# A change to a kernel

A Trainium2 kernel in raw Bass. Each change is traced through the code before it is run; then its result is given, and at the end why.

## The inputs

From the reference program:

~~~python
D_MODEL = 1024
BATCH = 1
SEQ = 512
DEPTH = 2
N_A_LAYERS = DEPTH // 2
N_B_LAYERS = DEPTH - N_A_LAYERS
SSM_GROUP = 16
SSM_GROUPS = D_MODEL // SSM_GROUP
SSM_STATE = 64
SSM_CHUNK = 128
DT_MIN = 1e-3
DT_MAX = 1e-1
HEAD_DIM = 64
N_HEADS = D_MODEL // HEAD_DIM
N_KV_HEADS = N_HEADS // 4
GQA_GROUP = N_HEADS // N_KV_HEADS
WINDOW = 128
ATTN_BLOCK = 128
ROPE_THETA = 500000.0
ROT_DIM = HEAD_DIM // 4
D_FF = 4 * D_MODEL
PLE_DIM = 256
RMS_EPS = 1e-6
NEG_INF = -1e30
RET_HEADS = 8
RET_DK = 64
RET_DV = 128
RET_CHUNK = 128
CONV_W = 1024
CONV_K = 3
MLA_HEADS = 8
MLA_NOPE = 128
MLA_ROPE = 64
MLA_DV = 128
Q_LORA = 384
KV_LORA = 256
ROPE_BASE = 10000.0
EPS = 1e-6
N_EVEN = (DEPTH + 1) // 2
N_ODD = DEPTH // 2
RET_QK = RET_HEADS * RET_DK
RET_V = RET_HEADS * RET_DV
EVEN_SPLITS = (RET_QK, RET_QK, RET_V, RET_V, CONV_W, CONV_W, CONV_W, CONV_W)
EVEN_IN = sum(EVEN_SPLITS)
EVEN_MIX = RET_V + CONV_W
MLA_QK = MLA_NOPE + MLA_ROPE
MLA_V = MLA_HEADS * MLA_DV
def setup_inputs(seed=0):
    out = dict(first_inputs(seed))
    for name, value in second_inputs(seed + 1).items():
        if name != "x":
            out[name + "_2"] = value
    return out
def setup_inputs(seed=0):
    import zlib
    import numpy as np
    out = dict(_drawn_inputs(seed))
    spreads = {}
    factors = {'norm_mix': 3.442,
     'ssm_lambda_re': 8.0,
     'kv_norm': 5.161,
     'attn_sinks': 3.323,
     'norm_ple': 8.0,
     'post_norm_2': 2.852,
     'even_conv_b_2': 8.0,
     'ret_gn_2': 5.016,
     'q_a_norm_2': 8.0,
     'kv_a_norm_2': 4.708}
    for name, (base, spread) in spreads.items():
        noise = np.random.default_rng([zlib.crc32(name.encode()), seed]).standard_normal(out[name].shape)
        drawn = base * np.exp(spread * noise) if base else spread * noise
        out[name] = __import__('jax').numpy.asarray(drawn.astype(out[name].dtype))
    for name, factor in factors.items():
        out[name] = (out[name] * factor).astype(out[name].dtype)
    return out
~~~

## The kernel

This version passes the check below. Parts that the changes do not touch are left out, as marked.

~~~python
from contextlib import ExitStack
import numpy as np
import concourse.bass as bass
from concourse import mybir
F32 = mybir.dt.float32
FR = mybir.dt.float32r
I32 = mybir.dt.int32
ALU = mybir.AluOpType
ACT = mybir.ActivationFunctionType
AX_X = mybir.AxisListType.X
P = 128
TOK = 512
D = 1024
KT = D // P
# ... lines 15 to 18 left out
NEG = -1e30
GR, GH, NST = 64, 16, 64
ST = P // GH
NC = TOK // ST
SG = 8
NSL = GR // SG
# ... lines 25 to 32 left out
RING = 4
SLOTS = 4
SLOTS1 = 6
LEAD = RING - 1
# ... lines 37 to 45 stand in the diff
N_OUT = {"eout": 8}
S0, SEG0, OUT0, NSTR, SEGS = {}, {}, {}, {}, {}
_s = _g = _o = 0
for _name, _n, _k in PHASES:
    S0[_name], SEG0[_name], OUT0[_name], NSTR[_name], SEGS[_name] = _s, _g, _o, _n, _k
    _s, _g, _o = _s + _n, _g + _n * _k, _o + N_OUT.get(_name, _n * _k)
NS = _s
assert NS % RING == 0
# ... lines 54 to 60 stand in the diff
CC = {}
# ... lines 62 to 82 left out
        self.eng, self.sem, self.n, self.at = eng, sem, 0, None
# ... lines 84 to 90 left out
        self.at, self.first = (i, per), self.n
# ... lines 92 to 94 left out
def program(nc, a):
    with ExitStack() as top:
        def sem(name):
            return top.enter_context(nc.semaphore(name))
        def area(stack, name, shape, dt=F32):
            return stack.enter_context(nc.sbuf_tensor(name, shape, dt))
        ps = top.enter_context(nc.psum_tensor("ps", [P, 8, 512], F32))
        NRM, SX, SY, SZ = 4, 5, 6, 7
        QB = (SZ, NRM)
        raw = area(top, "raw", [P, RING, D])
        cst = area(top, "cst", [P, NCC])
        gp = area(top, "gp", [P, NGC])
        with ExitStack() as s5:
# ... lines 108 to 115 left out
            swap2 = area(s5, "swap2", [P, 2, 512])
# ... lines 117 to 139 left out
            E2 = area(s5, "E2", [P, SG, P])
# ... lines 141 to 148 stand in the diff
        ev = area(main, "ev", [P, 2, TOK])
        sg = area(main, "sg", [P, TOK])
        sq = area(main, "sq", [P, TOK])
        acc = area(main, "acc", [P, TOK])
# ... lines 153 to 155 left out
        def pair(stack, name, tiles=KT):
            X[name] = (area(stack, name + "h", [P, tiles, TOK], FR), area(stack, name + "l", [P, tiles, TOK], FR))
        pair(main, "A")
        with ExitStack() as st:
            pair(st, "C")
            with ExitStack() as st2:
                pair(st2, "B")
                ple = area(st2, "ple", [P, KT, TOK])
# ... lines 164 to 186 left out
        with ExitStack() as st2:
            area(st2, "pad_c2", [P, 2 * KT * TOK])
            area(st2, "pad_b2", [P, 3 * KT * TOK + 1048])
            part = area(st2, "part", [P, 2, TOK])
# ... lines 191 to 206 left out
        lo_ready = sem("lo_ready")
        seg_done = sem("seg_done")
        evac = sem("evac")
        x_hi = sem("x_hi")
        x_lo = sem("x_lo")
# ... lines 212 to 227 left out
        vt_done = sem("vt_done")
# ... lines 229 to 235 stand in the diff
        tabs, ang, sq_x, ss_x, ss_ps, std_x, u_ready = (sem(n) for n in ("tabs", "ang", "sq_x", "ss_x", "ss_ps", "std_x", "u_ready"))
        c_ready = sem("c_ready")
        tn_ready, ang_made, ang_round = sem("tn_ready"), sem("ang_made"), sem("ang_round")
        u_gain, turns, w_ready = sem("u_gain"), sem("turns"), sem("w_ready")
# ... lines 240 to 246 stand in the diff
        sc_ps, sc_out, p_ready, pt_ps, pt_ready, o_ps, o_out = (sem(n) for n in ("sc_ps", "sc_out", "p_ready", "pt_ps", "pt_ready", "o_ps", "o_out"))
# ... lines 248 to 259 left out
        PAIRS = U1 // 2
# ... lines 261 to 267 stand in the diff
            shape = list(x.shape)
# ... lines 269 to 272 left out
        def matrices(eng, ch, out, tr, pw, pi, first, x, z, gs, op):
# ... lines 274 to 285 left out
        def toeplitz(eng, half, lags):
            eng.wait_ge(kst_ready, half + 1)
            eng.wait_ge(t_zero, 1)
            for t in lags:
# ... lines 290 to 295 stand in the diff
            return (G2[:, :, :], ET[:, :, :], E2[:, :, :], bt[:, :].rearrange("p (g n) -> p g n", g=SG))[sl % 4]
# ... lines 297 to 312 left out
        def _(sp):
# ... lines 314 to 318 left out
            sp.dma_start(u[:, :, :], a["xch"]).then_inc(in_x, 16)
# ... lines 320 to 326 stand in the diff
                    sp.dma_start(dst[64 * b:64 * b + 64, :], src[64 - 64 * b:128 - 64 * b, :]).then_inc(done, 16)
            for sl in range(NSL):
                sp.wait_ge(v_sb, sl + 1)
# ... lines 330 to 335 stand in the diff
                change_over(zsw, z2, zp)
# ... lines 337 to 354 stand in the diff
                    sp.wait_ge(rope_done, n - 1)
                for b in (0, 64):
                    for lo, hi in ((b, b + d), (b + d, b)):
                        sp.dma_start(part[lo:lo + d, n % 2, :], src[hi:hi + d, :]).then_inc(part_in[n % 2], 16)
            LAG = RING + LEAD
            def swaps_behind(t):
# ... lines 361 to 369 left out
                elif t == S0["even"] + KT + 3:
# ... lines 371 to 373 left out
            def single_strips(first, last):
                for i in range(first, last):
# ... lines 376 to 388 stand in the diff
            with sp.Fori(E1, NS // RING) as i:
                for r in range(RING):
                    next_strip(i, r)
# ... lines 392 to 399 left out
        def _(pool):
# ... lines 401 to 407 left out
            pool.wait_ge(e_ready, 1)
            clear(9, 2 * ST).then_inc(t_zero, 1)
            def low_strip(i, r):
                pool.wait_ge(hi_ready, RING * i + r + 1)
                for part in range(4):
                    cc = slice(part * D // 4, (part + 1) * D // 4)
                    last = nc.gpsimd.tensor_tensor(wlo[:, r, cc], raw[:, r, cc], whi[:, r, cc].bitcast(F32), ALU.subtract)
# ... lines 415 to 421 stand in the diff
                low_strip(0, r)
            I2, R2 = divmod(S0["q"] + 2, RING)
            with pool.Fori(1, I2) as i:
# ... lines 425 to 441 left out
        def _(act):
# ... lines 443 to 446 left out
            def split_strip(t, seg, slot=None, turn=None):
# ... lines 448 to 450 left out
                if not isinstance(seg, int) or seg > 0:
                    act.wait_ge(seg_done, seg)
                nc.scalar.activation(whi[:, slot, :], raw[:, slot, :], ACT.Copy).then_inc(hi_ready, 1)
            def ahead(name, l):
                t = S0[name] + l + LEAD
                if t < NS:
                    split_strip(t, SEG0[name] + SEGS[name] * l)
# ... lines 458 to 465 left out
            def high(dst, m, src, scale=None):
                if scale is None:
                    nc.scalar.activation(X[dst][0][:, m, :], src, ACT.Copy).then_inc(x_hi, 1)
                else:
                    nc.scalar.activation(X[dst][0][:, m, :], src, ACT.Copy, scale=scale).then_inc(x_hi, 1)
                xs[0] += 1
# ... lines 472 to 501 left out
            def sums(sl):
# ... lines 503 to 505 left out
                nc.scalar.copy(vsb[:, :], ps[:, SX, :]).then_inc(v_sb, 1)
# ... lines 507 to 514 left out
            def transposed(sl):
                for half in range(2):
                    act.wait_ge(et_ps, 2 * sl + half + 1)
                    nc.scalar.copy(ET[:, 4 * half:4 * half + 4, :], ps[:, 2 + half, :].rearrange("p (g n) -> p g n", g=4)).then_inc(et_sb, 1)
            def kernel_part(b):
                act.wait_ge(e_used, NSL // 2 * (b + 1))
                nc.scalar.copy(kst[:, b, :, :].rearrange("p h g -> p g h"), by_group(ps[:, b, :])).then_inc(k_out, 1)
# ... lines 522 to 527 stand in the diff
            angles(0, 0, GQ)
# ... lines 529 to 534 left out
            rotations(0)
# ... lines 536 to 541 stand in the diff
                    rounded(1)
                if sl == 1:
                    gains(3)
                if sl == 3:
                    angles(3, GQ // 2, GQ)
# ... lines 547 to 552 stand in the diff
                    gains(2)
# ... lines 554 to 568 left out
                if sl == NSL - 1:
                    act.wait_ge(e_ready, NSL)
                    flatten(1)
                    kernel_part(1)
                if sl == NSL - 2:
                    act.wait_ge(s_ready, 2)
# ... lines 575 to 582 left out
            def feature_highs(pair):
                act.wait_ge(yt_ps, pair + 1)
                nc.scalar.activation(X["B"][0][:, 2 * pair:2 * pair + 2, :].rearrange("p m (c t) -> p m c t", t=ST), features(pair), ACT.Copy).then_inc(x_hi, 2)
                xs[0] += 2
            toeplitz(act, 1, range(ST // 2))
            act.wait_ge(s_ready, NSL)
            gelu(0)
            gelu(1)
# ... lines 591 to 599 stand in the diff
            gelu(4)
            gelu(5)
            feature_highs(1)
# ... lines 603 to 617 stand in the diff
                answer(nc.scalar.activation(sg[:, :], ps[:, o % RING, :], ACT.Sigmoid))
                asked()
                high("A", m, h[:, m, :], gain("mlp0", m))
                answer(nc.scalar.activation(sq[:, :], h[:, m, :], ACT.Square))
            def mlp(layer):
# ... lines 623 to 644 left out
            def gate(layer):
                ahead(f"gate{layer}", 0)
                root(D)
                for m in range(KT):
# ... lines 649 to 652 left out
                    act.wait_ge(evac, OUT0[f"gate{layer}"] + m + 1)
# ... lines 654 to 661 left out
                if layer == 1:
                    act.wait_ge(seg_done, SEG0["even"])
# ... lines 664 to 667 left out
            act.wait_ge(seg_done, SEG0["kv"])
            act.wait_ge(x_lo, XT["kvq"] + 8)
            act.dma_start(rope1[:, :, :], a["rope1"]).then_inc(in_a1, 16)
            act.dma_start(msk1[:, :, :], a["msk1"]).then_inc(in_a1, 16)
            for m in range(KT):
                high("C", m, h[:, m, :], gain("mix1", m))
            root(D)
            for l in range(1, NSTR["kv"]):
                ahead("kv", l)
            ahead("q", 0)
            for j in range(2):
# ... lines 679 to 686 stand in the diff
                    for n in range(2):
# ... lines 688 to 698 left out
            for pair in range(PAIRS):
# ... lines 700 to 702 left out
                for un in (2 * pair, 2 * pair + 1):
                    act.wait_ge(pt_ps, un + 1)
                    nc.scalar.copy(pt1[:, un % 2, :], ps[:, 2 + un % 2, :]).then_inc(pt_ready, 1)
                if pair % 2 == 0 and pair:
                    m = pair // 2 - 1
                    act.wait_ge(o_ps, m + 1)
                    high("A", m, ps[:, SX + m % 2, :])
                if pair % 2 == 1 and (pair + 3) // 2 + 1 < NSTR["q"]:
# ... lines 711 to 726 stand in the diff
            ahead("even", 1)
# ... lines 728 to 730 left out
            nc.scalar.activation(sq[:, :], ps[:, SX, :], ACT.Sqrt, bias=eps, scale=1.0 / D).then_inc(nrm_std, 1)
            for l in range(2, 8):
                ahead("even", l)
            def value(n, dst, m, bank=SZ):
                act.wait_ge(vt_ps, n + 1)
                nc.scalar.copy(dst[:, :, m * P:(m + 1) * P], ps[:, bank, :].rearrange("p (n d) -> p n d", n=NB)).then_inc(vt_done, 1)
# ... lines 737 to 741 left out
            for m in range(8):
                ahead("even", 16 + m)
                act.wait_ge(evac, E0 + 16 + m + 1)
                nc.scalar.activation(sgr[:, m, :], ev[:, m % 2, :], ACT.Silu).then_inc(silu_done, 1)
            def head_squares(hh):
                act.wait_ge(r_ps, hh + 1)
                nc.scalar.activation(sq[:, :], ps[:, (SZ, SY)[hh % 2], :], ACT.Square).then_inc(ssq_ready, 1)
# ... lines 749 to 844 left out
        def _(pe):
            nrm = [0]
            def product(slot, k, bank, xh, xl, first, last):
                w = slice(k * P, (k + 1) * P)
                out = ps[:, bank, :]
                nc.tensor.matmul(out, whi[:, slot, w], xh, start=first, stop=False)
                nc.tensor.matmul(out, whi[:, slot, w], xl, start=False, stop=False)
                return nc.tensor.matmul(out, wlo[:, slot, w], xh, start=False, stop=last)
            def short_strip(name, l, per, k_tiles, x, xt, x0=0, banks=None, low=x_lo):
                slot = (S0[name] + l) % RING
                pe.wait_ge(lo_ready, S0[name] + l + 1)
                for q in range(per):
                    o = OUT0[name] + per * l + q
                    bank = o % RING if banks is None else banks[q]
                    if o >= RING:
                        pe.wait_ge(evac, o - RING + 1)
                    for k in range(k_tiles):
                        pe.wait_ge(low, xt + x0 + k + 1)
                        last = product(slot, q * k_tiles + k, bank, X[x][0][:, x0 + k, :], X[x][1][:, x0 + k, :], k == 0, k == k_tiles - 1)
                    last.then_inc(seg_done, 1)
            pe.wait_ge(in_d, 32)
            pe.wait_ge(in_cst, 32)
            def transpose_inputs(sl):
                pe.wait_ge(e_ready, sl + 1)
# ... lines 869 to 874 left out
            def kernel_products(sl, first, end):
                for g in range(first, end):
                    gg = sl * SG + g
                    last = nc.tensor.matmul(ps[:, gg // 32, gg % 32 * GH:(gg % 32 + 1) * GH], E[:, sl % 2, g, :], bC[:, 0, gg * GH:(gg + 1) * GH],
# ... lines 879 to 884 stand in the diff
                                        start=(k == 0), stop=(k == GR // SG - 1))
            last.then_inc(ss_ps, 1)
            transpose_inputs(0)
            for sl in range(NSL):
# ... lines 889 to 891 left out
                    pe.wait_ge(v_sb, sl)
# ... lines 893 to 898 stand in the diff
                if sl == NSL - 1:
                    kernel_products(sl - 1, SG // 2, SG)
                kernel_products(sl, 0, SG // 2 if sl == NSL - 2 else SG)
            def out_half(pair, g, b):
                return ps[64 * b:64 * b + 64, 2 * pair + g // 4, g % 4 * P:(g % 4 + 1) * P]
            def input_products(pair):
# ... lines 905 to 907 left out
                if pair in flat:
# ... lines 909 to 914 stand in the diff
                        lags = flat[pair][:, gg % (2 * SG), :] if pair in flat else T[:, pair // 2, :, gg % (GR // 2)]
                        nc.tensor.matmul(out_half(pair, g, b), u[:, gg, :], lags, start=(g % 4 == 0), stop=False)
            def state_products(pair):
                pe.wait_ge(g_ready, 2 * pair + 2)
                pe.wait_ge(s_ready, 2 * pair + 2)
# ... lines 920 to 940 left out
            input_products(3)
# ... lines 942 to 950 stand in the diff
                pe.wait_ge(evac, OUT0[name] + l - RING + 1)
                for k in range(KT):
                    if j == 0:
                        pe.wait_ge(x_lo, xt + step * k + 1)
                    last = product(slot, k, bank, X[x][0][:, k, :], X[x][1][:, k, :], k == 0, k == KT - 1)
                    if each is not None:
                        each(k)
                last.then_inc(seg_done, 1)
            def first_strips(name, n, x, xt, step=1, each=None):
                pe.wait_ge(lo_ready, S0[name] + n)
                pe.wait_ge(evac, OUT0[name] + n - RING)
                for k in range(KT):
                    pe.wait_ge(x_lo, xt + step * k + 1)
                    for l in range(n):
                        last = product((S0[name] + l) % RING, k, (OUT0[name] + l) % RING, X[x][0][:, k, :], X[x][1][:, k, :], k == 0, k == KT - 1)
                        if k == KT - 1:
                            last.then_inc(seg_done, 1)
                    if each is not None:
                        each(k)
            def strip_part(name, l, part, x, bank=NRM, ahead=0):
                slot = (S0[name] + l) % RING
                if part == 0:
                    pe.wait_ge(lo_ready, S0[name] + l + 1)
                    pe.wait_ge(evac, OUT0[name] + l - ahead)
                for k in (2 * part, 2 * part + 1):
                    last = product(slot, k, bank, X[x][0][:, k, :], X[x][1][:, k, :], k == 0, k == KT - 1)
                if part == 3:
                    last.then_inc(seg_done, 1)
# ... lines 979 to 982 left out
            def odd_strips():
                pe.wait_ge(lo_ready, S0["odd"] + 2)
                pe.wait_ge(evac, OUT0["odd"] + 2 - RING)
                for k in range(KT):
# ... lines 987 to 989 left out
                    pe.wait_ge(x_hi, XT["odd"] + k + 1)
# ... lines 991 to 993 left out
                    pe.wait_ge(x_lo, XT["odd"] + k + 1)
                    for slot, out in at:
                        last = nc.tensor.matmul(out, whi[:, slot, w], xl, start=False, stop=(k == KT - 1))
# ... lines 997 to 1005 stand in the diff
                    for l in range(n):
                        strip(name, l, l, x, xt, step)
                        if l == 0:
                            between()
            def norm(src=None, bank=NRM):
                nrm[0] += 1
                pe.wait_ge(ssq_ready, nrm[0])
                nc.tensor.matmul(ps[:, bank, :], C("ones"), acc[:, :] if src is None else src, start=True, stop=True).then_inc(nrm_ps, 1)
# ... lines 1014 to 1019 left out
                strips(f"gate{layer}", "B", XT[f"gate{layer}"], between=norm)
            def token_norm(i):
# ... lines 1022 to 1029 left out
                token_sums(sq, False, True).then_inc(nrm_ps, 1)
                pe.wait_ge(tok_rc, i + 1)
                for bank in (SY, SX)[:i + 1]:
                    for j in range(NB):
                        last = nc.tensor.matmul(ps[:, bank, j * P:(j + 1) * P], tok_rstd[:, j:j + 1].to_broadcast([P, P]), C("ident"), start=True, stop=True)
                    last.then_inc(nrm_bc, 1)
            def partners(src, bank, perm="perm2"):
                nc.tensor.matmul(ps[:, bank, :], C(perm), src, start=True, stop=True).then_inc(rope_ps, 1)
            def transposes(src, bank, n=NB):
# ... lines 1039 to 1046 stand in the diff
            strip("kv", 3, 3, "A", XT["kvq"])
            def key_partners(k):
                if k == 1:
                    pe.wait_ge(evac, OUT0["kv"] + 2)
                    partners(kv1[:, 0, :], SX, "perm1")
                    partners(kv1[:, 1, :], SY, "perm1")
            strip("q", 0, 0, "C", XT["kvq"] + 8, each=key_partners)
            pe.wait_ge(evac, OUT0["kv"] + 4)
# ... lines 1055 to 1093 left out
            def out_part(l, k):
                bank = QB[l] if l < 2 else (OUT0["wo"] + l) % RING
# ... lines 1096 to 1143 left out
            for l in range(3):
# ... lines 1145 to 1152 stand in the diff
            first_strips("even", 3, "C", XT["even"])
            nrm[0] += 1
            norm(acc2)
            nc.tensor.matmul(ps[:, SX, :], C("ones"), acc[:, :], start=True, stop=True).then_inc(nrm_ps, 1)
# ... lines 1157 to 1217 left out
            with pe.Fori(0, 2) as i:
                for j in range(8):
                    slot, bank = (S0["eout"] + j) % RING, (OUT0["eout"] + j // 2) % RING
# ... lines 1221 to 1223 left out
                    x, xt = ("A", XT["conv"]) if j % 2 == 0 else ("C", XT["ret"])
# ... lines 1225 to 1289 left out
        def _(dve):
# ... lines 1291 to 1355 left out
            def wrap_angles(q):
                gs = quarter(q)
                dve.wait_ge(ang_round, q + 1)
                V.scalar_tensor_tensor(Wc[:, gs, :], Wsn[:, gs, :], ROUND, Wc[:, gs, :], ALU.subtract, ALU.subtract).then_inc(turns, 1)
# ... lines 1360 to 1363 left out
            def scan(sl):
                gs = slice(sl * SG, (sl + 1) * SG)
                dve.wait_ge(v_sb, sl + 1)
                dve.wait_ge(w_ready, QUARTERS * sl // NSL + 1)
# ... lines 1368 to 1373 left out
            def turn_back(sl):
# ... lines 1375 to 1379 left out
                V.tensor_tensor(S[:, gs, 1:NC], gc(z1[:, :])[:, :, 0:NC - 1], gc(z3[:, :])[:, :, 0:NC - 1], ALU.subtract).then_inc(s_ready, 1)
                dve.wait_ge(s_ready, sl + 1)
            def inputs(sl):
                gs = slice(sl * SG, (sl + 1) * SG)
                if sl:
                    dve.wait_ge(e_ready, sl)
# ... lines 1386 to 1388 left out
                matrices(V, ch, E[:, sl % 2, :, :].rearrange("p g n -> p (g n)"), bt[:, :], pEr, sEi, 0, b1, b2, gs, ALU.add).then_inc(e_ready, 1)
# ... lines 1390 to 1395 stand in the diff
                    dve.wait_ge(y_ps, 2 * (sl // 2 - 1))
                if sl == 1:
                    dve.wait_ge(v_ps, NSL)
                gs = slice(sl * SG, (sl + 1) * SG)
                matrices(V, ch, out_place(sl).rearrange("p g n -> p (g n)"), second_place(sl).rearrange("p g n -> p (g n)"), pwr, pwi, 1,
                         by_group(bC[:, 0, :]), by_group(bC[:, 1, :]), gs, None if sl < 2 * SUMS else ALU.add).then_inc(g_ready, 1)
# ... lines 1402 to 1417 left out
            def kernel_diagonal(b):
                dve.wait_ge(in_k, 16)
# ... lines 1420 to 1444 left out
            def out_ready(name, o, ends=1):
                dve.wait_ge(seg_done, SEG0[name] + ends * (o + 1))
            def bank(name, o):
                return ps[:, (OUT0[name] + o) % RING, :]
            def low(dst, m, src, g=None):
                xs[0] += 1
                dve.wait_ge(x_hi, xs[0])
                hi, lo = X[dst][0][:, m, :].bitcast(F32), X[dst][1][:, m, :]
                if g is None:
                    V.tensor_tensor(lo, src, hi, ALU.subtract).then_inc(x_lo, 1)
                else:
                    V.scalar_tensor_tensor(lo, src, g, hi, ALU.mult, ALU.subtract).then_inc(x_lo, 1)
# ... lines 1457 to 1460 left out
            def add_square(last):
                dve.wait_ge(acc_add, adds[0])
                V.tensor_tensor(acc[:, :], acc[:, :], sq[:, :], ALU.add).then_inc(ssq_ready if last else acc_add, 1)
# ... lines 1464 to 1468 left out
            def scaled(name, o, dst, ends=1, at=None, by=None):
                out_ready(name, o, ends)
                V.tensor_tensor(dst, bank(name, o) if at is None else ps[:, at, :], (rstd if by is None else by)[:, :], ALU.mult).then_inc(evac, 1)
# ... lines 1472 to 1486 left out
            def feature_lows(pair):
                xs[0] += 2
                dve.wait_ge(x_hi, xs[0])
                for m in (2 * pair, 2 * pair + 1):
                    V.tensor_tensor(by_token(X["B"][1][:, m, :]), features(pair)[:, m % 2, :, :], by_token(X["B"][0][:, m, :].bitcast(F32)), ALU.subtract).then_inc(x_lo, 1)
            for sl in range(2, NSL):
                outputs(sl)
# ... lines 1494 to 1511 stand in the diff
# ... lines 1512 to 1515 left out
            for m in range(KT + 1):
                if m == 0:
                    dve.wait_ge(in_h, 32)
# ... lines 1519 to 1522 left out
                if m < KT:
                    answered()
                    out_ready("glu", 2 * m + 1)
                    V.tensor_tensor(ev[:, 0, :], bank("glu", 2 * m + 1), sg[:, :], ALU.mult).then_inc(evac, 2)
                if m < KT:
                    dve.wait_ge(evac, OUT0["glu"] + 2 * m + 2)
                    ask(V.tensor_tensor(h[:, m, :], h[:, m, :], ev[:, 0, :], ALU.add))
                    dve.wait_ge(to_act, asks[0])
            def mlp(layer):
                root()
                for kind, c in (("up", 0), ("up", 1), ("down", 0), ("up", 2), ("down", 1), ("up", 3), ("down", 2), ("down", 3)):
                    name = f"{kind}{layer}_{c}"
                    if kind == "up":
                        x = X[HIDDEN[layer][c % 2]]
                        with dve.Fori(0, 8 // RING) as i:
                            for j in range(RING):
                                o = RING * i + j
                                dve.wait_ge(seg_done, SEG0[name] + o + 1)
                                V.scalar_tensor_tensor(ev[:, 0, :], bank(name, j), 0.0, rstd[:, :], ALU.max, ALU.mult).then_inc(evac, 1)
                                dve.wait_ge(x_hi, xs[0] + o + 1)
                                V.tensor_tensor(x[1][:, o, :], sg[:, :], x[0][:, o, :].bitcast(F32), ALU.subtract).then_inc(x_lo, 1)
                        xs[0] += 8
                    elif c < CHUNKS - 1:
                        with dve.Fori(0, 8 // RING) as i:
                            for j in range(RING):
                                o = RING * i + j
                                dve.wait_ge(seg_done, SEG0[name] + o + 1)
                                V.tensor_tensor(h[:, o, :], bank(name, j), h[:, o, :], ALU.add).then_inc(evac, 1)
                    else:
                        dve.wait_ge(evac, OUT0[name])
                        start_sum()
                        for m in range(KT):
                            out_ready(name, m)
                            V.tensor_tensor(h[:, m, :], bank(name, m), h[:, m, :], ALU.add).then_inc(evac, 1)
# ... lines 1557 to 1560 left out
            def gate(layer):
# ... lines 1562 to 1569 left out
                def finish(m):
# ... lines 1571 to 1574 left out
                    else:
                        low("C", m, h[:, m, :], finpre[:, m:m + 1])
                        answered()
                        ch.link(V.tensor_tensor(acc2, acc2, cy[:, :], ALU.add))
                for m in range(KT + 1):
                    if m < KT:
                        scaled(name, m, ev[:, 0, :])
# ... lines 1582 to 1587 stand in the diff
                        dve.wait_ge(to_act, asks[0])
            V.memset(part[:, :, :], 0.0).then_inc(part_zero, 1)
            mlp(0)
            gate(0)
            for m in range(KT):
                low("C", m, h[:, m, :], gain("mix1", m))
            root()
            dve.wait_ge(seg_done, SEG0["kv"])
# ... lines 1596 to 1598 left out
            dve.wait_ge(evac, OUT0["kv"] + 2)
# ... lines 1600 to 1632 left out
            for pair in range(PAIRS):
# ... lines 1634 to 1644 left out
                    rotate_q(m)
# ... lines 1646 to 1654 stand in the diff
                out_ready("wo", m)
                V.tensor_tensor(h[:, m, :], bank("wo", m) if m >= 2 else ps[:, QB[m], :], h[:, m, :], ALU.add).then_inc(evac, 1)
                dve.wait_ge(evac, OUT0["wo"] + m + 1)
# ... lines 1658 to 1666 stand in the diff
            for m in range(KT):
                dve.wait_ge(hsq_made, m + 1)
                ch.link(V.tensor_tensor(acc[:, :], acc[:, :], hsq[:, m, :], ALU.add))
            V.scalar_tensor_tensor(acc2, acc[:, :], EPS, acc2, ALU.mult, ALU.add).then_inc(ssq_ready, 2)
# ... lines 1671 to 1701 left out
            E0 = OUT0["even"]
# ... lines 1703 to 1877 left out
def constants():
# ... lines 1879 to 1915 left out
    gen, first = np.where(band, 0.0, NEG), np.where(band & (kj >= P), 0.0, NEG)
# ... lines 1917 to 1921 left out
def strips_of(w, k_tiles=KT):
    K, M = w.shape
    per = KT // k_tiles
    b = w.reshape(k_tiles, P, M // P // per, per, P).transpose(2, 1, 3, 0, 4).reshape(M // P // per, P, per * k_tiles * P)
    return b if b.shape[2] == D else np.concatenate([b, np.zeros(b.shape[:2] + (D - b.shape[2],), w.dtype)], 2)
def layouts(v):
# ... lines 1928 to 1934 stand in the diff
        for c in range(CHUNKS):
            w[f"up{i}_{c}"] = strips_of(v["w_up"][i][:, c * D:(c + 1) * D])
            w[f"down{i}_{c}"] = strips_of(v["w_down"][i][c * D:(c + 1) * D])
        w[f"gate{i}"] = strips_of(v["w_ple_gate"][i])
    w["kv"] = np.concatenate([strips_of(v["w_k"]), strips_of(v["w_v"])])
# ... lines 1940 to 1963 left out
    xt = x.reshape(NC, ST, GR, GH)[:, ::-1]
# ... lines 1965 to 1974 left out
    return consts | {
        "w": np.concatenate([w[n] for n, _, _ in PHASES]), "gp": gpack, "lam": lam, "bc": bcp, "d16": d16,
# ... lines 1977 to 1982 stand in the diff
# ... lines 1983 to 1993 left out
~~~

## The check

Each version is built for the chip and then run in the instruction-level simulator with its race detector on. The run must end, and the outputs must be finite and agree with the reference within bounds. A version can fail by a data race, a semaphore race, a deadlock, NaN or inf, wrong values, a read of memory that it has not written, or a refusal by the build. The simulator fills memory that was never written with NaN and refuses most reads of bytes that still belong to an earlier tile. The race detector takes semaphore waits and drains, with what follows from them, as order. Queue order serves between TensorE's matmuls and transposes, except in the row-tile case below; on another engine it does not order a compute instruction's write after an earlier compute instruction's read, whatever the distance. It also counts as data races, when nothing orders them, two engines on one PSUM bank and 32-partition quadrant, reads included; two matmuls from different row tiles of one tiling mode into one bank and quadrant; and two Pool instructions in which different Q7 cores both read or both write the same 16 partitions, the cores being counted from each operand's start partition. A wait on an engine's compute instruction covers its earlier compute instructions. Most reads of SBUF or PSUM bytes last written under another tensor's name are refused, padding included.

## Change 1, to the kernel above

~~~diff
--- before.py
+++ after.py
@@ -37,9 +37,9 @@
 HIDDEN = ("BC", "AC")
 MLP_IN = ("A", "B")
 PHASES = [
-    ("proj0", 2, 4), ("glu", 16, 1),
+    ("glu", 16, 1),
     *[(f"{k}0_{c}", 8, 1) for k, c in (("up", 0), ("up", 1), ("down", 0), ("up", 2), ("down", 1), ("up", 3), ("down", 2), ("down", 3))],
-    ("gate0", 8, 1), ("kv", 4, 1), ("q", 8, 1), ("wo", 8, 1), ("proj1", 2, 4),
+    ("gate0", 8, 1), ("kv", 4, 1), ("q", 8, 1), ("wo", 8, 1),
     *[(f"{k}1_{c}", 8, 1) for k, c in (("up", 0), ("up", 1), ("down", 0), ("up", 2), ("down", 1), ("up", 3), ("down", 2), ("down", 3))],
     ("gate1", 8, 1), ("even", 56, 1), ("eout", 16, 1), ("odd", 6, 1), ("qb", 6, 2), ("kvb", 4, 4), ("mgate", 8, 1), ("oout", 8, 1),
 ]
@@ -54,7 +54,7 @@
 XT = {}
 _x = 0
 for _name, _n in [("y", 8), ("mlp0", 8), ("hid0_0", 8), ("hid0_1", 8), ("hid0_2", 8), ("hid0_3", 8), ("gate0", 8),
-                  ("kvq", 16), ("o", 8), ("p1", 2), ("mlp1", 8), ("hid1_0", 8), ("hid1_1", 8), ("hid1_2", 8), ("hid1_3", 8),
+                  ("kvq", 16), ("o", 8), ("mlp1", 8), ("hid1_0", 8), ("hid1_1", 8), ("hid1_2", 8), ("hid1_3", 8),
                   ("gate1", 8), ("even", 8), ("conv", 8), ("ret", 8), ("odd", 8), ("lat", 5), ("oo", 8)]:
     XT[_name] = _x
     _x += _n
@@ -141,8 +141,7 @@
         main = top.enter_context(ExitStack())
         whi = area(main, "whi", [P, RING, D], FR)
         wlo = area(main, "wlo", [P, RING, D], FR)
-        with ExitStack() as p0:
-            X = {"P": tuple(area(p0, "P" + part, [P, 2, TOK], FR) for part in "hl")}
+        X = {}
         h = area(main, "h", [P, KT, TOK])
         rcos = area(main, "rcos", [P, TOK])
         rsin = area(main, "rsin", [P, TOK])
@@ -229,7 +228,11 @@
         silu_done = sem("silu_done")
         dve_ch, act_ch = sem("dve_ch"), sem("act_ch")
         in_cst, in_lam, in_bc, in_x, in_d = sem("in_cst"), sem("in_lam"), sem("in_bc"), sem("in_x"), sem("in_d")
-        in_h, in_p, in_pos, in_k = sem("in_h"), sem("in_p"), sem("in_pos"), sem("in_k")
+        in_h, in_pos, in_k = sem("in_h"), sem("in_pos"), sem("in_k")
+        in_p = sem("in_p")
+        in_pw = [sem("in_pw0"), sem("in_pw1")]
+        ple_ps, ple_sb, ple_in = sem("ple_ps"), sem("ple_sb"), sem("ple_in")
+        ple_out = [sem("ple_out0"), sem("ple_out1")]
         in_a1, in_rt, in_cm = sem("in_a1"), sem("in_rt"), sem("in_cm")
         fin, out_sem = sem("fin"), sem("out_sem")
         fin_low, scaled_y, rstd_sb, pool_mul = sem("fin_low"), sem("scaled_y"), sem("rstd_sb"), sem("pool_mul")
@@ -240,7 +243,6 @@
         e_ready, e_used, et_ps, et_sb, v_ps, v_sb, vp, d_ready, z_ready, zp, s_ready = (
             sem(n) for n in ("e_ready", "e_used", "et_ps", "et_sb", "v_ps", "v_sb", "vp", "d_ready", "z_ready", "zp", "s_ready"))
         k_out = sem("k_out")
-        p_hi, p_lo = sem("p_hi"), sem("p_lo")
         t_flat = sem("t_flat")
         kst_ready, t_zero, g_ready, y_ps, yg_ready, yt_ps = (sem(n) for n in ("kst_ready", "t_zero", "g_ready", "y_ps", "yg_ready", "yt_ps"))
         toep = [sem("toep0"), sem("toep1")]
@@ -261,7 +263,8 @@
         U3 = MH * NB
         MSCALE = float(MN + MR) ** -0.5
         LAT_K = {"qb": 3, "kvb": 2}
-        p_raw = swap2
+        PT, PT_SLICE = 2 * KT, 2
+        ple_park = nc.dram_tensor("ple_park", (2, KT, P, TOK), F32, kind="Internal").ap()
         squares = (sq, cy)
         def over(x, axis, n):
             x = x.unsqueeze(axis)
@@ -290,6 +293,7 @@
                 eng.dma_start(T[GH * (ST - 1 - t):P, half, GH * t:GH * (t + 1), :], kst[0:GH * (t + 1), half, :, :]).then_inc(toep[half], 16)
         flat = {1: bB[:, :, :].rearrange("p b (g n) -> p (b g) n", n=P),
                 3: Wsn[:, GR // 2:GR, :].rearrange("p (g a) c -> p g (a c)", a=P // NC)}
+        park = [E2[:, 4 * b:4 * b + 4, :].rearrange("p g n -> p (g n)") for b in range(2)]
         def out_place(sl):
             return (G if sl // 2 % 2 == 0 else E)[:, sl % 2, :, :]
         def second_place(sl):
@@ -320,7 +324,11 @@
             sp.dma_start(bB[:, :, :], a["bc"][:, 0:2, :]).then_inc(in_bc, 16)
             sp.dma_start(bC[:, :, :], a["bc"][:, 2:4, :]).then_inc(in_bc, 16)
             sp.dma_start(d16[:, :], a["d16"]).then_inc(in_k, 16)
-            for r in range(RING):
+            for r in range(2):
+                sp.dma_start(raw[:, r, :], a["pw"][0, r, :, :]).then_inc(in_pw[r], 16)
+            for layer in range(2):
+                sp.dma_start(raw[:, 2 + layer, :].rearrange("p (k t) -> p k t", k=2), a["p"][layer, :, :, :]).then_inc(in_p, 16)
+            def first_strip(r):
                 sp.dma_start(raw[:, r, :], a["w"][r, :, :]).then_inc(raw_in[r], 16)
             def change_over(dst, src, done):
                 for b in range(2):
@@ -330,6 +338,13 @@
                 if sl:
                     sp.wait_ge(z_ready, sl)
                 change_over(vsw, vsb, vp)
+                if sl in (2, 4):
+                    sp.wait_ge(ple_ps, 2 * sl)
+                    sp.dma_start(raw[:, sl // 2 - 1, :], a["pw"][1, sl // 2 - 1, :, :]).then_inc(in_pw[sl // 2 - 1], 16)
+                if sl == 6:
+                    sp.wait_ge(ple_ps, 12)
+                    first_strip(0)
+                    first_strip(2)
                 sp.wait_ge(z_ready, sl + 1)
                 if sl:
                     sp.wait_ge(s_ready, sl)
@@ -337,18 +352,20 @@
                 if sl == NSL // 2 + 1:
                     toeplitz(sp, 0, range(6, ST))
             toeplitz(sp, 1, range(ST // 2, ST))
-            sp.wait_ge(s_ready, NSL)
-            sp.dma_start(p_raw[:, :, :], a["p"][0, :, :, :]).then_inc(in_p, 16)
+            sp.wait_ge(ple_ps, PT)
+            first_strip(1)
+            first_strip(3)
+            sp.wait_ge(e_ready, NSL)
+            sp.wait_ge(g_ready, NSL)
+            sp.dma_start(h[:, 0:KT // 2, :], a["xfm"][:, 0:KT // 2, :]).then_inc(in_h, 16)
             def next_strip(i, r):
                 sp.wait_ge(lo_ready, RING * i + (r - RING + 1))
                 sp.dma_start(raw[:, r, :], a["w"][RING * i + r, :, :]).then_inc(raw_in[r], 16)
-            for r in range(RING):
-                next_strip(1, r)
             sp.wait_ge(y_ps, NSL)
             sp.dma_start(rcos[:, :].bitcast(I32), a["pos"].partition_broadcast(P)).then_inc(in_pos, 16)
             sp.dma_start(h[:, KT // 2:KT, :], a["xfm"][:, KT // 2:KT, :]).then_inc(in_h, 16)
-            sp.wait_ge(seg_done, SEG0["glu"])
-            sp.dma_start(h[:, 0:KT // 2, :], a["xfm"][:, 0:KT // 2, :]).then_inc(in_h, 16)
+            for r in range(RING):
+                next_strip(1, r)
             def swap(n, src, d, made):
                 sp.wait_ge(evac, made)
                 if n >= 5:
@@ -376,13 +393,32 @@
                     for r in range(RING):
                         next_strip(i, r)
                         swaps_behind(RING * i + r - LAG)
+            def ple_back(layer, first, seg):
+                sp.wait_ge(seg_done, seg)
+                if layer == 0:
+                    for b in range(2):
+                        sp.wait_ge(ple_out[b], 8 * PT)
+                for i in range(first, first + 2):
+                    for r in range(RING):
+                        next_strip(i, r)
+                        m = RING * (i - first) + r
+                        sp.dma_start(ple[:, m, :], ple_park[layer, m, :, :]).then_inc(ple_in, 16)
             Q0, Q1 = (S0["kv"] + LAG) // RING, -(-(S0["q"] + KT + LAG) // RING)
+            P0, P1 = S0["up0_0"] // RING + 2, S0["up1_0"] // RING + 4
             E0, E1 = (S0["even"] + LAG) // RING, -(-(S0["even"] + KT + 4 + LAG) // RING)
-            with sp.Fori(2, Q0) as i:
+            with sp.Fori(2, P0) as i:
+                for r in range(RING):
+                    next_strip(i, r)
+            ple_back(0, P0, SEG0["glu"] + 16)
+            with sp.Fori(P0 + 2, Q0) as i:
                 for r in range(RING):
                     next_strip(i, r)
             single_strips(Q0, Q1)
-            with sp.Fori(Q1, E0) as i:
+            with sp.Fori(Q1, P1) as i:
+                for r in range(RING):
+                    next_strip(i, r)
+            ple_back(1, P1, SEG0["wo"] + 8)
+            with sp.Fori(P1 + 2, E0) as i:
                 for r in range(RING):
                     next_strip(i, r)
             single_strips(E0, E1)
@@ -415,7 +451,6 @@
                 last.then_inc(lo_ready, 1)
             pool.wait_ge(g_ready, NSL)
             low_strip(0, 0)
-            pool.wait_ge(p_lo, 2)
             low_strip(0, 1)
             pool.wait_ge(y_ps, 7)
             for r in range(2, RING):
@@ -522,6 +557,14 @@
             def flatten(pair):
                 act.wait_ge(toep[pair // 2], 16 * ST)
                 nc.scalar.copy(flat[pair].rearrange("p g n -> p n g"), T[:, pair // 2, :, 2 * SG:4 * SG]).then_inc(t_flat, 1)
+            def ple_tile(i):
+                act.wait_ge(ple_ps, i + 1)
+                if i >= 2:
+                    act.wait_ge(ple_out[i % 2], 16 * (i // 2))
+                nc.scalar.copy(park[i % 2], ps[:, SY + i % 2, :]).then_inc(ple_sb, 1)
+            def park_tile(i):
+                act.wait_ge(ple_sb, i + 1)
+                act.dma_start(ple_park[i // KT, i % KT, :, :], park[i % 2]).then_inc(ple_out[i % 2], 16)
             TOEP = {NSL // 2 + 1: range(3), NSL // 2 + 2: range(3, 6)}
             gains(0)
             gains(1)
@@ -536,6 +579,7 @@
             for sl in range(NSL):
                 if sl:
                     sums(sl)
+                    park_tile(2 * sl - 1)
                 nc.scalar.copy(dec[:, :, 1:NC], over(tab[:, M8, sl * SG:(sl + 1) * SG], 2, NC - 1)).then_inc(d_ready, 1)
                 if sl == 0:
                     angles(1, 10, GQ)
@@ -547,6 +591,11 @@
                     rounded(3)
                 if sl + 1 < NSL:
                     transposed(sl + 1)
+                ple_tile(2 * sl)
+                ple_tile(2 * sl + 1)
+                park_tile(2 * sl)
+                if sl == NSL - 1:
+                    park_tile(2 * sl + 1)
                 if sl % 2 == 1 and sl + 1 < NSL:
                     rotations(sl // 2 + 1)
                 if sl == 0:
@@ -591,9 +640,6 @@
             flatten(3)
             gelu(2)
             gelu(3)
-            act.wait_ge(in_p, 16)
-            for k in range(2):
-                nc.scalar.activation(X["P"][0][:, k, :], p_raw[:, k, :], ACT.Copy).then_inc(p_hi, 1)
             feature_highs(0)
             for t in range(1, LEAD):
                 split_strip(t, 0)
@@ -603,15 +649,15 @@
             gelu(6)
             gelu(7)
             feature_highs(2)
-            ahead("proj0", 0)
-            ahead("proj0", 1)
+            ahead("glu", 0)
             feature_highs(3)
             asked()
             ch.link(nc.scalar.activation(rcos[:, :], rsin[:, :], ACT.Abs))
             nc.scalar.activation(rsin[:, :], rsin[:, :], ACT.Sin, scale=C("half"))
             answer(nc.scalar.activation(rcos[:, :], rcos[:, :], ACT.Sin, bias=C("halfpi"), scale=-1.0))
             for m in range(KT):
-                ahead("glu", 2 * m)
+                if m:
+                    ahead("glu", 2 * m)
                 ahead("glu", 2 * m + 1)
                 o = OUT0["glu"] + 2 * m
                 act.wait_ge(seg_done, SEG0["glu"] + 2 * m + 1)
@@ -679,8 +725,6 @@
                 act.wait_ge(vt_ps, j + 1)
                 nc.scalar.copy(v1[:, :, j * P:(j + 1) * P], ps[:, NRM, :].rearrange("p (n d) -> p n d", n=NB)).then_inc(vt_done, 1)
             ahead("q", 1)
-            act.dma_start(sq[:, :], a["p"][1, :, 0, :]).then_inc(in_p, 16)
-            act.dma_start(acc[:, :], a["p"][1, :, 1, :]).then_inc(in_p, 16)
             def exp1(pair):
                 asked()
                 for un in (2 * pair, 2 * pair + 1):
@@ -711,16 +755,11 @@
                     ahead("q", (pair + 3) // 2 + 1)
             act.wait_ge(o_ps, KT)
             high("A", KT - 1, ps[:, SX + (KT - 1) % 2, :])
-            act.wait_ge(in_p, 48)
-            for k in range(2):
-                high("C", k, (sq, acc)[k][:, :])
             for m in range(KT):
                 ahead("wo", m)
                 act.wait_ge(evac, OUT0["wo"] + m + 1)
                 high("B", m, h[:, m, :], gain("mlp1", m))
                 answer(nc.scalar.activation(sq[:, :], h[:, m, :], ACT.Square))
-            for l in range(2):
-                ahead("proj1", l)
             mlp(1)
             gate(1)
             E0 = OUT0["even"]
@@ -879,6 +918,17 @@
                                             start=True, stop=True)
                 if end == SG:
                     last.then_inc(e_used, 1)
+            def ple_product(i):
+                layer, m = divmod(i, KT)
+                pe.wait_ge(in_p, 32)
+                pe.wait_ge(in_pw[m // 4], 16 * (layer + 1))
+                if i >= 2:
+                    pe.wait_ge(ple_sb, i - 1)
+                for k in range(2):
+                    w = m % 4 * 2 + k
+                    last = nc.tensor.matmul(ps[:, SY + i % 2, :], raw[:, m // 4, w * P:(w + 1) * P], raw[:, 2 + layer, k * TOK:(k + 1) * TOK],
+                                            start=(k == 0), stop=(k == 1))
+                last.then_inc(ple_ps, 1)
             pe.wait_ge(sq_x, 1)
             for k in range(GR // SG):
                 last = nc.tensor.matmul(ps[:, NRM, :], blk[:, :], S[:, k * SG:(k + 1) * SG, :].rearrange("p g c -> p (g c)"),
@@ -893,6 +943,8 @@
                 for g in range(SG):
                     last = nc.tensor.matmul(ps[:, SX, g * NC:(g + 1) * NC], ET[:, g, :], u[:, sl * SG + g, :], start=True, stop=True)
                 last.then_inc(v_ps, 1)
+                for i in range(PT_SLICE * sl, PT_SLICE * (sl + 1)):
+                    ple_product(i)
                 if sl + 1 < NSL:
                     transpose_inputs(sl + 1)
                 pe.wait_ge(c_ready, 1)
@@ -909,6 +961,8 @@
                     pe.wait_ge(t_flat, pair // 2 + 1)
                 if pair == 2:
                     pe.wait_ge(v_sb, NSL)
+                if pair == 3:
+                    pe.wait_ge(ple_sb, PT)
                 for g in range(SG):
                     for b in range(2):
                         gg = (2 * pair + b) * SG + g
@@ -942,9 +996,20 @@
             features_of(1)
             state_products(3)
             features_of(2)
-            pe.wait_ge(x_lo, XT["y"] + 4)
-            short_strip("proj0", 0, 4, 2, "P", 0, low=p_lo)
+            def glu_part(l, first, end):
+                if first == 0:
+                    pe.wait_ge(lo_ready, l + 1)
+                for k in range(first, end):
+                    pe.wait_ge(x_lo, XT["y"] + k + 1)
+                    last = product(l, k, l, X["B"][0][:, k, :], X["B"][1][:, k, :], k == 0, k == KT - 1)
+                if end == KT:
+                    last.then_inc(seg_done, 1)
+            glu_part(0, 0, 4)
             features_of(3)
+            glu_part(1, 0, 4)
+            for first in (4, 6):
+                for l in range(2):
+                    glu_part(l, first, first + 2)
             def strip(name, l, j, x, xt, step=1, each=None):
                 slot, bank = (S0[name] + j) % RING, (OUT0[name] + j) % RING
                 pe.wait_ge(lo_ready, S0[name] + l + 1)
@@ -997,9 +1062,9 @@
                         if k == KT - 1:
                             last.then_inc(seg_done, 1)
                     add_squares(k)
-            def strips(name, x, xt, step=1, n=8, between=None):
+            def strips(name, x, xt, step=1, n=8, between=None, first=0):
                 if between is None:
-                    with pe.Fori(0, n // RING) as i:
+                    with pe.Fori(first, n // RING) as i:
                         for j in range(RING):
                             strip(name, RING * i + j, j, x, xt, step)
                 else:
@@ -1039,8 +1104,9 @@
                 for k in range(n):
                     last = nc.tensor.transpose(ps[:, bank, k * P:(k + 1) * P], src[:, k * P:(k + 1) * P], C("ident"))
                 return last
-            short_strip("proj0", 1, 4, 2, "P", 0, low=p_lo)
-            strips("glu", "B", XT["y"], n=16)
+            for l in range(2, RING):
+                glu_part(l, 0, KT)
+            strips("glu", "B", XT["y"], n=16, first=1)
             mlp(0)
             first_strips("kv", 3, "A", XT["kvq"])
             norm()
@@ -1145,8 +1211,6 @@
                 out_part(l, KT - 1)
             for l in range(3, KT):
                 strip("wo", l, l, "A", XT["o"])
-            for l in range(2):
-                short_strip("proj1", l, 4, 2, "C", XT["p1"])
             mlp(1)
             def even(l):
                 strip("even", l, l, "C", XT["even"])
@@ -1390,6 +1454,9 @@
             def outputs(sl):
                 if sl:
                     dve.wait_ge(g_ready, sl)
+                if sl == 2:
+                    for b in range(2):
+                        dve.wait_ge(ple_out[b], 8 * PT)
                 if sl in (2, 3):
                     dve.wait_ge(e_used, NSL + sl - 3)
                 elif sl >= 4:
@@ -1494,18 +1561,8 @@
             dve.wait_ge(g_ready, NSL)
             feature_lows(0)
             feature_lows(1)
-            dve.wait_ge(p_hi, 2)
-            dve.wait_ge(lo_ready, 1)
-            for k in range(2):
-                V.tensor_tensor(X["P"][1][:, k, :], p_raw[:, k, :], X["P"][0][:, k, :].bitcast(F32), ALU.subtract).then_inc(p_lo, 1)
             feature_lows(2)
-            for m in range(4):
-                out_ready("proj0", m)
-                V.tensor_copy(ple[:, m, :], bank("proj0", m)).then_inc(evac, 1)
             feature_lows(3)
-            for m in range(4, KT):
-                out_ready("proj0", m)
-                V.tensor_copy(ple[:, m, :], bank("proj0", m)).then_inc(evac, 1)
             dve.wait_ge(in_pos, 16)
             ch.link(V.tensor_copy(rsin[:, :], rcos[:, :].bitcast(I32)))
             ch.link(V.tensor_scalar(rsin[:, :], rsin[:, :], C("inv"), None, ALU.mult))
@@ -1582,6 +1639,7 @@
                     if m:
                         finish(m - 1)
                     if m < KT:
+                        dve.wait_ge(ple_in, 16 * KT * (layer + 1))
                         answered()
                         ch.link(V.tensor_tensor(ev[:, 1, :], sg[:, :], ple[:, m, :], ALU.mult))
                         ask(V.tensor_tensor(h[:, m, :], h[:, m, :], ev[:, 1, :], ALU.add))
@@ -1646,9 +1704,6 @@
                 if pair % 2 == 1 and pair >= 3:
                     low("A", m - 3, ps[:, SX + (m - 3) % 2, :])
             low("A", KT - 1, ps[:, SX + (KT - 1) % 2, :])
-            dve.wait_ge(in_p, 48)
-            for k in range(2):
-                low("C", k, (sq, acc)[k][:, :])
             dve.wait_ge(x_lo, xs[0])
             start_sum()
             for m in range(KT):
@@ -1658,9 +1713,6 @@
                 low("B", m, h[:, m, :], gain("mlp1", m))
                 answered()
                 add_square(m == KT - 1)
-            for o in range(8):
-                out_ready("proj1", o)
-                V.tensor_copy(ple[:, o, :], bank("proj1", o)).then_inc(evac, 1)
             mlp(1)
             gate(1)
             dve.wait_ge(acc_add, adds[0])
@@ -1928,7 +1980,7 @@
     consts = constants()
     heads = [(2 * j + b) * GQA + g for j in range(2) for g in range(GQA) for b in range(2)]
     hc = (np.array(heads)[:, None] * HD + np.arange(HD)[None, :]).ravel()
-    w = {"proj0": strips_of(v["w_ple_proj"][0], 2), "proj1": strips_of(v["w_ple_proj"][1], 2)}
+    w = {}
     glu = strips_of(v["ssm_w_glu"][0])
     w["glu"] = np.stack([glu[8:], glu[:8]], 1).reshape(16, P, D)
     for i in range(2):
@@ -1977,6 +2029,7 @@
         "gch": np.tile(v["norm_mix"][0].reshape(GR, GH).T, (ST, 1)),
         "xch": xt.transpose(1, 3, 2, 0).reshape(P, GR, NC),
         "xfm": x.T.reshape(KT, P, TOK).transpose(1, 0, 2),
+        "pw": np.stack([strips_of(v["w_ple_proj"][i], 2) for i in range(2)]),
         "p": v["p"][:, 0].transpose(0, 2, 1).reshape(2, 2, P, TOK).transpose(0, 2, 1, 3),
         "pos": v["positions_2"][0],
     }
~~~

### Trace

1. Hunks, in the diff's order.
- `PHASES`, `XT`: proj0, proj1 and p1 go, so every S0, SEG0, OUT0 and XT offset shifts.
- `X = {}`: tensor P, which shared bytes with the first half of `h`, is gone.
- New semaphores in_pw, ple_ps, ple_sb, ple_in, ple_out; p_hi and p_lo go. New DRAM `ple_park`; `park` is two halves of E2.
- SP: `raw` first holds pw (slots 0, 1) and p (slots 2, 3). First strips load later, `h` half 0 loads earlier, and `ple_back` brings ple from DRAM.
- Pool: the p_lo wait goes.
- ACT: `ple_tile` and `park_tile` are added; the P splits go.
- PE: `ple_product` writes banks SY and SZ; `glu_part` replaces proj0 and the first four glu strips.
- DVE: waits on ple_out and ple_in are added; the copies into ple go.
- Host: `pw` is added.

2. Do the offsets still close? The phases sum to 16+64+8+4+8+8+64+8+56+16+6+6+4+8+8 = 284, a multiple of 4. OUT0 and SEG0 lose 8, later 16, so banks modulo 4 are unchanged. S0 is up0_0 16, kv 88, q 92, wo 100, up1_0 108, even 180. The SP loops run 2..6, 6..8, 8..23, 23..27, 27..31, 31..33, 33..46, contiguous. `I2, R2` becomes (23, 2); the Pool lines that use R2 are left out. `xs` loses two increments on both ACT and DVE, matching p1.

3. Operands of `ple_product`. `strips_of(w, 2)` lays columns out as (output in strip, k, 128), and `w = m % 4 * 2 + k` picks that. p is [P, 2, 512] in one 1024-wide slot. Both operands are fp32 in SBUF, and the output is one bank with start at k=0 and stop at k=1. Legal and correct.

4. Reuse of `raw`. Tiles 0-3 use slot 0, 4-7 slot 1, 8-11 slot 0, 12-15 slot 1. SP at sl=2 waits `ple_ps` 4 before refilling slot 0, and at sl=4 waits 8 for slot 1. At sl=6 it waits 12, which frees slot 0 and layer 0's p in slot 2. Slots 1 and 3 wait for 16. PE asks in_pw for 16 or 32 and in_p for both transfers. No overwrite is possible.

5. Parking. Tile 0: PE writes SY, ACT copies it to E2's first half, ple_sb becomes 1, and the DMA follows. Tile 2 on PE waits `ple_sb` 1; tile 2 on ACT waits `ple_out[0]` 16. In slice 4, tile 8 waits ple_out[0] 64, and tiles 0, 2, 4, 6 were issued before. Tile 15 waits ple_out[1] 112, and `park_tile(13)` was issued at the start of slice 7. Each semaphore has one transfer in flight. PE's products in slice sl need only ACT's copies from slice sl-1, so no cycle forms with `transposed(sl + 1)`.

6. E2 is next written by `outputs(2)` through `second_place`, after both ple_out reach 128 = 8 × 16. Banks 6 and 7 are next written by `input_products(3)`, after `ple_sb` 16. Both close.

7. Return of ple. Each `ple_back` issues 8 transfers of 16, so ple_in reaches 128 and then 256, as DVE asks. Layer 0 waits 16 glu segments and both ple_out; layer 1 waits the wo segments, long after gate0 read ple. Strips up to 23 and 123 are loaded before those waits, so PE can reach them.

8. `h` half 0 now waits e_ready and g_ready at NSL. Earlier, P was written there by ACT after gelu(3), and its low part by DVE after `feature_lows(1)`. `outputs(7)` implies y_ps 4, but nothing printed implies 6. Which earlier tensor owns those bytes is in left-out lines, so this stays open. The dropped p_lo wait before wlo slot 1 waited for DVE's reads of `p_raw`, and those reads are gone.

9. PE's new glu order. The old code had `pe.wait_ge(x_lo, XT["y"] + 4)` before proj0 wrote banks 0-3. That covered all DVE reads of features pairs 0 and 1. Now `glu_part(0, 0, 4)` waits lo_ready 1 and, at k=0, only x_lo 1, and then starts bank 0. Is bank 0 free at x_lo 1?

10. DVE runs `feature_lows(0)` as two instructions: m=0 reads `features(0)[:, 0]` and sets x_lo 1; m=1 reads `features(0)[:, 1]` and sets 2. The lo_ready wait reaches back only to g_ready NSL, which precedes both. So bank 0 is safe only if m=1 lies wholly outside it.

11. The view `features` is left out. `out_half` puts slices b=0 and b=1 on partitions 0-63 and 64-127 of the same two banks. A 128×128 transpose for one token offset t then gives 128 columns holding both b halves. Eight offsets make 1024 columns, four per bank. Under that layout each m spans both banks, and m=1 still reads bank 0 after x_lo 1. The old all-four wait fits this layout; one bank per m would also fit it. The Trainium skill (PSUM) says a TensorE write and a VectorE read on one bank and quadrant collide even at disjoint columns.

12. Remaining order. `glu_part(1, 0, 4)` writes bank 1 after x_lo 4, parts 2 and 3 write banks 2 and 3 after x_lo 8, and `strips(first=1)` starts at l=4 with evac 1. `ahead("glu", 0)` splits strip 3 and `ahead("glu", 1)` strip 4 after one segment. `features_of(3)` needs only gelu(7), so nothing deadlocks.

13. Weighing. Parking, counts and strip bookkeeping close. The weak place is the lost x_lo 4 wait before bank 0: with features laid out by token offset across two banks, PE's first glu matmul and DVE's m=1 subtraction meet in bank 0 unordered. The early `h` load is a second, smaller doubt. The forecast is a data race in PSUM, held with moderate confidence because the view itself is not printed.

Verdict before the run: it fails with a data race (chance of passing: 45 in 100).

### Result

The version failed with a data race.

~~~text
PsumBankConflict: PSUM bank conflict (core 0): PE WRITE(ps) and the earlier DVE READ(ps) both use PSUM bank 0, partitions 0-31, and nothing orders them: the earlier instruction is DVE instruction #176 and engine PE is only synchronized with DVE instructions through #175.
Prior Instruction I-11511 : DVE TensorTensor out=[dt.float32r@Bl_set+512:[[4096, 128], [1, 512]]] in=[dt.float32@ps_set+64:[[4096, 128], [1, 64], [128, 8]], dt.float32@Bh_set+512:[[4096, 128], [1, 512]]] op=AluOpType.subtract  update:S[x_lo]++1
Current Instruction I-3938 :  PE Matmult wait:S[x_lo]>=1 out=[dt.float32@ps_set:[[4096, 128], [1, 512]]] in=[dt.float32r@Bh_set:[[4096, 128], [1, 512]], dt.float32r@whi_set:[[4096, 128], [1, 128]]] start_tensor_calc=True stop_tensor_calc=False tile_size=(128, 128) tile_position=(0, 0) 
~~~

## Trying a fix

Steps 9 to 11 found it: I-3938 is `glu_part(0, 0, 4)` writing bank 0 at `x_lo` 1, while I-11511, DVE #176, reads it for m=1. Both m read banks 0 and 1, so `x_lo` 2 must precede the first product; later strips already wait further.

~~~diff
--- before.py
+++ after.py
@@ -1000,4 +1000,5 @@
                 if first == 0:
                     pe.wait_ge(lo_ready, l + 1)
+                    pe.wait_ge(x_lo, XT["y"] + 2)
                 for k in range(first, end):
                     pe.wait_ge(x_lo, XT["y"] + k + 1)
~~~

At `x_lo` 2 both subtractions of pair 0 have left bank 0. Bank 1 is first written after `x_lo` 4, banks 2 and 3 after 8. No cycle forms: the same call already waits for 4 at k=3, before `features_of(3)`. No space or count changes. What remains is a later fault that the early stop hid, likeliest in the left-out Pool lines, since `R2` goes from 0 to 2, or in the return of `ple`. Chance of passing: 76 in 100.

The patched version passed the check.

The run confirms that a wait for `x_lo` 2 frees bank 0; it was not run on a chip. The patch cures the fault and gives up only the start of the first glu product between the pair's two subtractions; for strips 1 to 3 the line adds nothing. That m=0 also reads both banks is inferred, as `features` is left out. The doubt about Pool's `R2` lines was a guess, which the pass does not bear out.

## Why change 1 failed

The deciding rule, that a TensorE write may not meet a VectorE read in one bank and quadrant, is on the Trainium skill's PSUM page and in the check. Before the change, `pe.wait_ge(x_lo, XT["y"] + 4)` kept the reads of pairs 0 and 1 ahead of `proj0`'s writes to banks 0 to 3; the change deleted it. A run on a chip may go wrong too: that page reports `PSUM_COLLISION` and wrong read data, and the matmul can also overwrite columns that m=1 still needs.

The trace in hindsight. Steps 9 to 11 decided it. Step 1 is false in one detail: from `XT` only `("p1", 2)` goes, so its offsets from "y" to "o" stay and only those from "mlp1" on shift, by 2; the verdict does not rest on it.

Step 11 inferred the column layout because `features` is left out; the message confirms it for m=1.

The open doubt of step 8, loading `h` half 0 after `e_ready` and `g_ready` reach NSL, stands unchanged in the patched version, so the simulator found no fault in it; who owned those bytes earlier stays unprinted. Step 12 says `features_of(3)` "needs only gelu(7)" without that function printed; the passing run shows no deadlock there, but does not prove the exact wait. Step 6 likewise saw no earlier writer of E2 only among printed lines.

To carry over. When a removed block carried a semaphore wait and a new matmul takes over its PSUM bank, count which reads the remaining wait covers: the first tile's increment does not free a bank that several tiles' strided reads share.
